# A change to a kernel

A Trainium2 kernel in raw Bass. Each change is traced through the code before it is run; then its result is given, and at the end why.

## The inputs

From the reference program:

~~~python
D_MODEL = 1024
BATCH = 1
SEQ = 256
DEPTH = 2
GRID_W = 64
CTX_LEN = 256
N_EVEN = (DEPTH + 1) // 2
N_ODD = DEPTH // 2
N_MOD = 6
A_HEAD_DIM = 64
A_WIDTH = D_MODEL // 2
A_HEADS = A_WIDTH // A_HEAD_DIM
DECAY_RANK = 64
ICLR_RANK = 64
GATE_RANK = 128
DECAY_SCALE = math.exp(-0.5)
GN_EPS = 64e-5
A_PROJ = 3 * A_WIDTH + 2 * DECAY_RANK + 2 * ICLR_RANK + GATE_RANK
A_SPLITS = (A_WIDTH, 2 * A_WIDTH, 3 * A_WIDTH,
            3 * A_WIDTH + DECAY_RANK, 3 * A_WIDTH + 2 * DECAY_RANK,
            3 * A_WIDTH + 2 * DECAY_RANK + ICLR_RANK, 3 * A_WIDTH + 2 * DECAY_RANK + 2 * ICLR_RANK)
B_WIDTH = D_MODEL // 2
B_BLOCK_DIM = 64
B_BLOCKS = B_WIDTH // B_BLOCK_DIM
CONV_W = 4
LRU_C = 8.0
EVEN_PROJ = A_PROJ + 2 * B_WIDTH
EVEN_MIX = A_WIDTH + B_WIDTH
C_QK_DIM = 64
C_V_DIM = 2 * C_QK_DIM
C_HEADS = D_MODEL // C_V_DIM
C_WIDTH = C_HEADS * C_V_DIM
Q_BLOCK = 128
ROPE_BASE = 10000.0
N_KEYS = 128
N_EXPERTS = N_KEYS * N_KEYS
PEER_HEADS = 8
PEER_QDIM = 256
~~~

The reference program's inputs, by name, type and shape:

~~~text
x: float32 [1, 256, 1024]
c: float32 [1, 1024]
ctx: float32 [1, 256, 1024]
c_ctx: float32 [1024]
w_mod: float32 [2, 1024, 6144]
b_mod: float32 [2, 6144]
even_w_in: float32 [1, 1024, 2944]
even_mu: float32 [1, 1920]
even_w_out: float32 [1, 1024, 1024]
rwkv_w0: float32 [1, 2, 512]
rwkv_w_up: float32 [1, 2, 64, 512]
rwkv_a0: float32 [1, 2, 512]
rwkv_a_up: float32 [1, 2, 64, 512]
rwkv_g_up: float32 [1, 128, 512]
rwkv_k_k: float32 [1, 512]
rwkv_k_a: float32 [1, 512]
rwkv_r_k: float32 [1, 8, 64]
rwkv_ln_w: float32 [1, 512]
rwkv_ln_b: float32 [1, 512]
lru_conv_w: float32 [1, 4, 512]
lru_conv_b: float32 [1, 512]
lru_wa: float32 [1, 2, 8, 64, 64]
lru_ba: float32 [1, 2, 512]
lru_wx: float32 [1, 2, 8, 64, 64]
lru_bx: float32 [1, 2, 512]
lru_lam: float32 [1, 2, 512]
attn_w_qkv: float32 [1, 1024, 3072]
attn_q_g: float32 [1, 64]
attn_k_g: float32 [1, 64]
attn_lam_q1: float32 [1, 64]
attn_lam_k1: float32 [1, 64]
attn_lam_q2: float32 [1, 64]
attn_lam_k2: float32 [1, 64]
attn_sub_g: float32 [1, 128]
attn_w_o: float32 [1, 1024, 1024]
peer_w_q: float32 [2, 1024, 2048]
peer_keys: float32 [2, 2, 128, 128]
peer_u: float32 [2, 16384, 1024]
peer_v: float32 [2, 16384, 1024]
~~~

## The kernel

This version passes the check below. Parts that the changes do not touch are left out, as marked.

~~~python
import math
from contextlib import ExitStack
import numpy as np
import concourse.bass as bass
from concourse import mybir
F32 = mybir.dt.float32
U32 = mybir.dt.uint32
ALU = mybir.AluOpType
ACT = mybir.ActivationFunctionType
AX = mybir.AxisListType.X
P = 128
D = 1024
KD = D // P
TILES = 4
TOK = TILES * P
SEG = TOK // 2
HEADS = 8
HD = 64
AW = HEADS * HD
# ... lines 20 to 23 left out
MOD_CHUNKS = 6 * D // 512
FIRST_CHUNKS = 2 * D // 512
GROUPS = 4
# ... lines 27 to 37 left out
TOPK = 16
NKEYS = 128
LAM_INIT = 0.8 - 0.6 * math.exp(-0.3)
# ... lines 41 to 43 left out
    def __init__(self, eng, sem):
        self.eng, self.sem, self.n = eng, sem, 0
# ... lines 46 to 51 left out
    def __init__(self, nc, psum=True):
        self.nc, self.stack, self.handles = nc, ExitStack(), []
        Phase.made += 1
        if psum:
            self.ps = self.stack.enter_context(nc.psum_tensor(f"psum_{Phase.made}", [P, 8, 512], F32))
    def sb(self, name, shape, dt=F32):
        return self.stack.enter_context(self.nc.sbuf_tensor(f"{name}_{Phase.made}", shape, dt))
    def sems(self, *names):
        new = [self.nc.alloc_semaphore(f"{n}_{Phase.made}") for n in names]
        self.handles += new
        return new
# ... lines 63 to 101 left out
def modulation(nc, a, ident, X, scol, sel, z, zT, wring, spare, modcol, load_next):
    HALVES, RING = 2 * FIRST_CHUNKS, MOD_RING
# ... lines 104 to 110 left out
        scolz = spare[:, 2, 0:32 * KD].rearrange("p (k c) -> p k c", k=KD)
        ss = ph.sb("ss", [P, TILES])
        ps = ph.ps
        c_in, sel_in, b_in, scol_zero, scol_done, tanh_done, half_done, silu_done, part_mm, acc_done, sums_mm, row_done, col_mm, col_done = ph.sems(
            "c_in", "sel_in", "b_in", "scol_zero", "scol_done", "tanh_done", "half_done", "silu_done", "part_mm", "acc_done", "sums_mm", "row_done", "col_mm", "col_done")
# ... lines 116 to 239 left out
def shift_scale_act(nc, modcol, layer, zT, source, ks, segs, done=None):
# ... lines 241 to 249 left out
def groups(nc, bank, scol, weight, ks):
    for i, k in enumerate(ks):
        g = 32 * (k % GROUPS)
        m = nc.tensor.matmul(bank[g:g + 32], scol[:, k], weight[:, i], start=(k < GROUPS), stop=(k >= KD - GROUPS))
    return m
LRU_CHUNKS = [(0, c) for c in range(FIRST_CHUNKS, MOD_CHUNKS)]
LATE_CHUNKS = MOD_CHUNKS - FIRST_CHUNKS
def keep_busy(nc, bank, ident, rhs, count):
    for _ in range(count):
        nc.tensor.matmul(bank, ident, rhs, start=True, stop=True)
# ... lines 260 to 262 left out
def plus_one(n):
    return 1.0 if n // 2 in (SCALE1, SCALE2) else 0.0
def row_of(mod, layer, seg, part):
    return mod[layer, seg, part * D:(part + 1) * D].partition_broadcast(P)
def project_and_recur(nc, a, ident, zT, paR, rkv, kk, low, xb, gateF, wmod, wmod_in, wring, w_in, gw, gcol, gate_in,
                      yT, mod, scol, sel, rows, row_out):
    RING, PADS, BANKS, SEGW, SLOTS, HALF_RING = IN_RING, 3, 3, SEG + 4, len(row_out), 2
    CONVS, FIRST_A, UNITS = 4, IN_CHUNKS - A_CHUNKS, 8
# ... lines 271 to 275 left out
    with Phase(nc) as ph:
# ... lines 277 to 287 left out
        scolz = ph.sb("scolz", [P, KD, 32])
# ... lines 289 to 293 left out
        ps = ph.ps
        turn_mm, turned, ss_done, std_done = ph.sems("turn_mm", "turned", "ss_done", "std_done")
        c_in, mm_done, evac_done, pad_used, own, zero_done = ph.sems(
            "c_in", "mm_done", "evac_done", "pad_used", "prj_dve", "zero_done")
        scol_zero, scol_ready, part_mm, acc_done, sums_mm, row_done = ph.sems(
            "scol_zero", "scol_ready", "part_mm", "acc_done", "sums_mm", "row_done")
# ... lines 300 to 303 left out
        with nc.Block() as block:
# ... lines 305 to 387 left out
            def _(act):
                act.wait_ge(zero_done, 1)
                def evacuate(i):
# ... lines 391 to 397 left out
                    bank = ps[:, i % BANKS].rearrange("p (s t) -> p s t", s=2)
# ... lines 399 to 538 left out
def rwkv_scan(nc, a, ident, low, rkv, kk, O, KT, rows_out):
    UNITS = [(0, 0), (1, 1), (0, 1), (1, 0), (0, 2), (1, 3), (0, 3), (1, 2)]
    NU = len(UNITS)
# ... lines 542 to 544 left out
    with Phase(nc) as ph:
# ... lines 546 to 571 left out
        X = ph.sb("X", [P, HEADS, HD])
# ... lines 573 to 579 left out
        ps = ph.ps
# ... lines 581 to 605 left out
        with nc.Block() as block:
# ... lines 607 to 615 left out
            def _(pe):
# ... lines 617 to 623 left out
                def sums(n):
# ... lines 625 to 646 left out
                def scores(n, side, banks, ready, pair):
                    for h in (2 * pair, 2 * pair + 1):
                        i = 2 * (h // 4) + h % 2
                        m = nc.tensor.matmul(ps[:, banks[i], place(h):place(h) + 256], side[half(h), n % 2, pair], qrF[half(h), n % 2, pair],
                                             start=True, stop=True)
                        if pair % 2:
                            m.then_inc(ready, 1)
# ... lines 654 to 778 left out
            def _(act):
# ... lines 780 to 789 left out
                def sums(n):
# ... lines 791 to 811 left out
                for d in range(2):
                    rows = slice(HD * d, HD * d + HD)
# ... lines 814 to 895 left out
            def _(dve):
# ... lines 897 to 931 left out
                for n, (d, t) in enumerate(UNITS):
# ... lines 933 to 948 left out
                    def turn_off_blocks(g):
                        dve.wait_ge(y_done, 2 * (LEVELS * n + LEVELS - 2) + g + 1)
                        for lo in (0, HD):
                            at = lambda x: slice(lo + x.start, lo + x.stop)
# ... lines 953 to 1013 left out
def rwkv_finish(nc, a, ident, low, rkv, O, KT, yT, modcol, scol, sel):
    with Phase(nc) as ph:
        rows = ph.sb("rows", [P, 2, AW])
# ... lines 1017 to 1026 left out
        scolz = ph.sb("scolz", [P, KD, 32])
# ... lines 1028 to 1030 left out
        scol_zero, scol_ready, o_read, part_mm, acc_done, rsum_mm, rsum_done, row_done, b_in, col_mm, col_done, row_own = ph.sems(
            "scol_zero", "scol_ready", "o_read", "part_mm", "acc_done", "rsum_mm", "rsum_done", "row_done", "b_in", "col_mm", "col_done", "row_own")
        ps = ph.ps
        shift_in, sq_done, sum_done, gt_done = ph.sems("shift_in", "sq_done", "sum_done", "gt_done")
        c_in, th_done, sg_done, o_mm, g_mm, var_done, std_done, rk_done, bonus_done, tr_mm, ev_done, own, pool_own = ph.sems(
# ... lines 1036 to 1149 left out
def out_and_experts(nc, a, layer, ident, tiles, weight, yT, X, mod, home, ahead=None, after=None):
    RING, DIAGS, AHEAD = 8, 4, 2
    NT = len(tiles)
# ... lines 1153 to 1159 left out
    NU = len(tiles) * HEADS
    SEGS = sorted({t // 2 for t in tiles})
    seg_of = lambda i: SEGS.index(tiles[i] // 2)
    col = lambda i: slice(P * (tiles[i] % NT), P * (tiles[i] % NT) + P)
    PROJ_BANK = lambda i: 4 + 2 * (i % 2)
    HALF = P // 2
    upper, lower = slice(0, HALF), slice(HALF, P)
# ... lines 1167 to 1169 left out
    with Phase(nc) as ph:
        h, scores, ring, w_q, bc, hcur, gate, sums, qT = home
        hT = yT
        keys = ph.sb("keys", [P, 2, NKEYS])
# ... lines 1174 to 1184 left out
        at = ph.sb("at", [P, 2, TOPK], U32)
# ... lines 1186 to 1200 left out
        ps = ph.ps
        q_mm, q_done, s_mm, s_done = ph.sems("q_mm", "q_done", "s_mm", "s_done")
        k_in, wf_in, wq0_in, wq1_in, g2_in = ph.sems("k_in", "wf_in", "wq0_in", "wq1_in", "g2_in")
        g1_in, bc_in = ph.sems("g1_first", "g1_second"), ph.sems("bc_first", "bc_second")
        wq_in = (wq0_in, wq1_in)
        w_in = ahead[1] if ahead else ph.sems(*[f"wout_in{k}" for k in range(KD)])
        proj_mm, ps_read, x_done, ss_done, mean_done, std_done, h_done, tr_mm, ev_done, table_done, out_own = ph.sems(
            "proj_mm", "ps_read", "x_done", "ss_done", "mean_done", "std_done", "h_done", "tr_mm", "ev_done", "table_done", "out_own")
        (c_in, routed, max_done, exp_done, dot_done, gelu_done, diag_done, mm_done, out_done, h_ready, added, route_own, unit_own,
         tile_own, pad_done) = ph.sems(
            "c_in", "routed", "max_done", "exp_done", "dot_done", "gelu_done", "diag_done", "mm_done", "out_done", "h_ready", "added",
            "route_own", "unit_own", "tile_own", "pad_done")
        row_in = ph.sems(*[f"row_in{i}" for i in range(RING)])
# ... lines 1214 to 1220 stand in the diff
                if not ahead:
                    for k in range(KD):
                        sp.dma_start(w_out[k], weight[:, k]).then_inc(w_in[k], 16)
                for i, seg in enumerate(SEGS):
                    sp.dma_start(gate[:, i], row_of(mod, layer, seg, GATE1)).then_inc(g1_in[i], 16)
                    for j, part in enumerate((SHIFT2, SCALE2)):
                        sp.dma_start(bc[:, j, i], row_of(mod, layer, seg, part)).then_inc(bc_in[i], 16)
                    if i == 0:
                        for m in range(2):
                            sp.dma_start(w_q[:, m], a["w_q"][layer, m]).then_inc(wq_in[m], 16)
                        sp.dma_start(keys[:], a["keys"][:, layer]).then_inc(k_in, 16)
                        for m in range(2):
# ... lines 1233 to 1238 stand in the diff
                    sp.wait_ge(q_mm, 2 if c < 2 * AHEAD + 2 else c - 1)
                    sp.dma_start(w_q[:, c % 2], a["w_q"][layer, c % (2 * HEADS)]).then_inc(wq_in[c % 2], 16)
                if after:
                    nxt.sync(sp)
            @block.gpsimd
            def _(pool):
                for n in range(NU):
                    pool.wait_ge(routed, n + 1)
                    for j in range(TOPK):
                        s = n * TOPK + j
                        if s == RING - 1:
                            pool.wait_ge(q_mm, 2 * AHEAD)
# ... lines 1251 to 1258 left out
            def _(act):
# ... lines 1260 to 1279 left out
                def unit(n, slot, t0=0):
                    for j in range(TOPK):
                        if n_is_last(n):
                            nxt.scalar_row(act, (n - LAST) * TOPK + j)
                        if j == EXP_AT and n_routes(n):
                            act.wait_ge(max_done, n + 2)
                            nc.scalar.activation(ex[:], best[:], ACT.Exp, bias=nmax[:], accum_out=total[:]).then_inc(exp_done, 1)
                        if slot is not None and j in Q_COPY_AT:
                            copy_query(slot, Q_COPY_AT.index(j), t0)
                        act.wait_ge(dot_done, n * TOPK + j + 1)
# ... lines 1290 to 1292 left out
                def n_is_last(n):
                    return after is not None and isinstance(n, int) and n >= LAST
                def n_routes(n):
# ... lines 1296 to 1305 stand in the diff
                    nc.scalar.activation(sums[upper, 0:512], ps[upper, 0], ACT.Copy)
                    nc.scalar.activation(sums[upper, 512:D], ps[lower, 0], ACT.Copy)
                    nc.scalar.activation(sums[lower, 0:512], ps[lower, 1], ACT.Copy)
                    nc.scalar.activation(sums[lower, 512:D], ps[upper, 1], ACT.Copy).then_inc(out_done, 1)
                def root(i):
                    act.wait_ge(x_done, i + 1)
                    nc.scalar.activation(h[:, i], X[:, tiles[i]], ACT.Square, accum_out=ss[:, i:i + 1]).then_inc(ss_done, 1)
                    act.wait_ge(mean_done, i + 1)
                    nc.scalar.activation(ss[:, i:i + 1], ss[:, i:i + 1], ACT.Sqrt).then_inc(std_done, 1)
# ... lines 1315 to 1356 left out
                if NT > 2:
                    with act.Fori(1, NT - 1) as t:
                        with act.Fori(0, HEADS) as hd:
                            unit(t * HEADS + hd, None)
                        tile_end(t)
# ... lines 1362 to 1373 stand in the diff
                def query(slot, m, t0, lo, hi):
# ... lines 1375 to 1380 left out
                    if hi == KD:
                        i.then_inc(q_mm, 1)
                def score(slot, m, t0):
                    pe.wait_ge(q_done, slot * 2 + m + 1)
                    pe.wait_ge(s_done, slot * 2 + m - 1)
# ... lines 1386 to 1481 left out
            def _(dve):
# ... lines 1483 to 1566 left out
                def unit(i, n, scored=None):
# ... lines 1568 to 1572 left out
                    for j in range(TOPK):
# ... lines 1574 to 1578 left out
                        nc.vector.tensor_tensor_reduce(u, u, hcur[:], 1.0, 0.0, ALU.mult, ALU.add,
                                                       dots[:, j:j + 1]).then_inc(dot_done, 1)
# ... lines 1581 to 1584 left out
                        if isinstance(n, int) and after and n >= LAST:
                            if n == LAST and j == ADD_AT:
                                add(i - 1)
                            nxt.vector_row(dve, (n - LAST) * TOPK + j)
                    make_diag(n, TOPK - 2, step)
                    make_diag(n, TOPK - 1, step)
                    dve.wait_ge(diag_done, n * TOPK + TOPK)
# ... lines 1592 to 1601 stand in the diff
                        unit(0, 0, 2 * AHEAD)
                    if after and i == NT - 1:
                        for n in range(LAST, NU):
# ... lines 1605 to 1611 left out
                add(NT - 1)
                if after:
                    nxt.vector_end(dve)
class NextProjection:
    CHUNKS = (2, 3, 0, 1, 4, 5)
# ... lines 1617 to 1628 stand in the diff
        held = flat[:, tiles[-1] * D:(tiles[-1] + 1) * D]
        self.rope = held[:, 0:4 * HD].rearrange("p (t b n) -> p t b n", t=2, b=2)
        self.tabs = held[:, 4 * HD:12 * HD].rearrange("p (s t b n) -> p s t b n", s=2, t=2, b=2)
        self.w = [h_w[:, 2 * D * i:2 * D * (i + 1)].rearrange("p (k n) -> p k n", k=GROUPS) for i in range(self.W_SLOTS)]
        self.w_ring = [ring[:, i].rearrange("p (k n) -> p k n", k=GROUPS) for i in range(8)]
        self.z = h_w[:, 6 * D:7 * D]
        self.sq = h_w[:, 6 * D:7 * D].rearrange("p (b n) -> p b n", b=2)
        self.nat = h_w[:, 7 * D:8 * D].rearrange("p (b n) -> p b n", b=2)
        self.t1, self.t2 = v[:, tiles[-1], 0:512], v[:, tiles[-1], 512:D]
# ... lines 1638 to 1643 stand in the diff
         self.head_done, self.v_done, self.fold_own, self.rope_own, self.late_zero, self.late_scol, self.late_mm, self.late_ev, self.late_done, self.late_own) = ph.sems(
            "rope_in", "gain_in", "half_mm", "group_mm", "z_sq", "z_mean", "z_std", "z_root", "z_done", "z_mm", "z_ev",
            "z_ev2", "sq_done", "red_done", "mean2_done", "std2_done", "root2_done", "nat_done", "turned_done", "head_mm",
            "head_done", "v_done", "fold_own", "rope_own", "late_zero", "late_scol", "late_part_mm", "late_ev", "late_half_done", "late_own")
        self.w_in = ph.sems(*[f"w_next_in{i}" for i in range(self.W_SLOTS)])
        self.tail_in = ph.sems(*[f"w_tail_in{i}" for i in range(5)])
        self.late_in = ph.sems(*[f"w_late_in{i}" for i in range(len(self.LATE_SLOTS))])
        self.groups = []
# ... lines 1652 to 1662 left out
        for n, c in enumerate(self.CHUNKS):
            last = 0
            for i, g in enumerate(self.of_chunk[n]):
                last = max(last + 1, ends[g] + 4)
# ... lines 1667 to 1678 left out
    def bank(self, g):
# ... lines 1680 to 1685 left out
    def sync(self, sp):
        a = self.a
        sp.wait_ge(self.q_mm, 2 * (HEADS + 2))
        sp.dma_start(self.rope, a["c_rope"]).then_inc(self.rope_in, 16)
        sp.dma_start(self.gain[:], a["qk_g"]).then_inc(self.gain_in, 16)
        sp.wait_ge(self.h_ready, TILES)
        for n in range(2 * len(self.CHUNKS)):
# ... lines 1693 to 1696 left out
                else:
                    sp.wait_ge(self.group_mm, self.of_chunk[used // 2][-1] + 1)
# ... lines 1699 to 1706 stand in the diff
        return by_pe[i], sum(1 for x in by_pe if x == by_pe[i])
    def late_slot(self, chunk, half):
        i = self.LATE_ORDER.index((chunk, half))
        return i, self.w_ring[self.LATE_SLOTS[i % len(self.LATE_SLOTS)]], i % len(self.LATE_SLOTS), 16 * (i // len(self.LATE_SLOTS) + 1)
    def gpsimd(self, pool):
        rows = TILES * HEADS * TOPK
        for i, (chunk, half) in enumerate(self.LATE_ORDER):
            if i < len(self.LATE_SLOTS):
                pool.wait_ge(self.mm_done, self.diags + rows - 8 + self.LATE_SLOTS[i] + 1)
            else:
                by_pe, count = self.late_before(i - len(self.LATE_SLOTS))
                pool.wait_ge(self.late_mm if by_pe else self.late_done, count)
            _, slot, s, _ = self.late_slot(chunk, half)
            pool.dma_start(slot, self.a["w_mod"][1, FIRST_CHUNKS + chunk, :, GROUPS * half:GROUPS * half + GROUPS]).then_inc(self.late_in[s], 16)
    def turn_z(self, pe, i, banks):
        pe.wait_ge(self.z_done, i + 1)
        for k in range(KD):
            m = self.nc.tensor.transpose(self.ps[:, banks[k // 4], (k % 4) * P:(k % 4) * P + P], self.z[:, k * P:(k + 1) * P], self.ident[:])
        m.then_inc(self.z_mm, 1)
# ... lines 1726 to 1764 left out
    def late_groups(self, pe, chunk, bank):
        for half in range(2):
            _, w, s, landed = self.late_slot(chunk, half)
            pe.wait_ge(self.late_in[s], landed)
            groups(self.nc, self.ps[:, bank], self.scolz, w, range(GROUPS * half, GROUPS * half + GROUPS)).then_inc(self.late_mm, 1)
    def tensor_end(self, pe):
        last = self.tiles[-1]
        for r in range(HEADS * TOPK, self.last_row + 1):
            self.tensor_row(pe, r)
# ... lines 1774 to 1781 stand in the diff
            if c == 5:
                pe.wait_ge(self.late_ev, 1)
            for k in range(KD):
# ... lines 1785 to 1787 left out
                else:
                    at = {(2, 0): 0, (2, 1): 1, (3, 0): 2, (3, 1): 3, (4, 0): 4}[c, half]
                    w = self.w_ring[at]
                    if k % 4 == 0:
                        pe.wait_ge(self.tail_in[at], 16)
                ins = self.nc.tensor.matmul(self.ps[:, bank], self.zT[:, last, k], w[:, k % 4], start=(k == 0), stop=(k == KD - 1))
            ins.then_inc(self.group_mm, 1)
# ... lines 1795 to 1801 stand in the diff
    def square_z(self, act, i):
# ... lines 1803 to 1805 left out
        self.nc.scalar.activation(out, self.X[:, self.tiles[i]], ACT.Square, accum_out=self.ss[:, i:i + 1]).then_inc(self.z_sq, 1)
    def root_z(self, act, which, n):
        act.wait_ge(self.z_mean, n)
        self.nc.scalar.activation(self.ss[:, which], self.ss[:, which], ACT.Sqrt).then_inc(self.z_std, 1)
    def make_z(self, act, i, n):
# ... lines 1811 to 1813 left out
        self.nc.scalar.activation(self.z, self.X[:, self.tiles[i]], ACT.Identity, scale=self.ss[:, i:i + 1]).then_inc(self.z_done, 1)
# ... lines 1815 to 1843 left out
    def scalar_row(self, act, r):
# ... lines 1845 to 1873 left out
        if r - 6 in self.scale_at:
            g = self.scale_at[r - 6]
            self.keep_heads(act, self.order(g), self.bank(g), self.groups[g][1], self.groups[g][2])
        if r in self.copy_at:
            g = self.copy_at[r]
            self.keep_values(act, g, self.bank(g), self.groups[g][1], self.groups[g][2])
# ... lines 1880 to 1885 stand in the diff
    def scalar_end(self, act):
        last, q0 = self.tiles[-1], len(self.heads_of)
        act.wait_ge(self.added, 4)
# ... lines 1889 to 1897 stand in the diff
                self.keep_values(act, g, b, c, last)
# ... lines 1899 to 1902 left out
                self.scale_heads(act, q, 5 + c - 2, b, range(HEADS))
# ... lines 1904 to 1910 stand in the diff
        dve.wait_ge(self.z_sq, n)
# ... lines 1912 to 1916 left out
        tt = self.nc.vector.tensor_tensor
# ... lines 1918 to 1939 left out
        tt, group = self.nc.vector.tensor_tensor, lambda x: x.rearrange("p (g d) -> p g d", d=HD)
# ... lines 1941 to 1988 left out
    def add_half(self, dve, chunk, half):
        i, w, s, landed = self.late_slot(chunk, half)
        dve.wait_ge(self.late_in[s], landed)
        step = 3 * (self.late_before(i)[1] - 1)
# ... lines 1993 to 2002 left out
        ins.then_inc(self.late_done, 1)
        dve.wait_ge(self.late_done, self.late_before(i)[1])
    def vector_end(self, dve):
        last, q0 = self.tiles[-1], len(self.heads_of)
        by_dve = [x for x in self.LATE_ORDER if x[0] >= self.PE_LATE]
        dve.wait_ge(self.added, 4)
        self.mean_z(dve, slice(3, 4), 4)
        self.invert_z(dve, slice(3, 4), 2)
        self.add_half(dve, *by_dve[0])
        dve.wait_ge(self.z_mm, 4)
        for k in range(4, KD):
            ins = self.nc.vector.tensor_scalar(self.zT[:, last, k], self.ps[:, 3, (k - 4) * P:(k - 3) * P], self.modcol[:, 1, 1, k, last // 2:last // 2 + 1],
# ... lines 2015 to 2024 stand in the diff
            self.invert_heads(dve, q, q + 1, 5 + n)
# ... lines 2026 to 2032 stand in the diff
    PART = 2 * D
    with Phase(nc) as ph:
        lams = ph.sb("lams", [P, 4, HD])
        sub_g = ph.sb("sub_g", [P, P])
        lp = ph.sb("lp", [P, 2, HD])
        ls = ph.sb("ls", [P, 2])
        nlam = ph.sb("nlam", [P, 1])
# ... lines 2040 to 2043 left out
        late_b = space[:, 3 * PART:3 * PART + D].rearrange("p (j n) -> p j n", n=512)
        late_row = space[:, 3 * PART + D:4 * PART].rearrange("p (j n) -> p j n", n=512)
        nmax = ph.sb("nmax", [P, 2, 2])
        tot = ph.sb("tot", [P, 2, 2])
        inv = ph.sb("inv", [P, 2, 2])
# ... lines 2049 to 2054 stand in the diff
        ones_done, late_mm, late_done, lb_in, late_out = ph.sems("ones_done", "late_mm", "late_done", "lb_in", "late_out")
        c_in, ls_done, lam_exp, s_mm, max_done, exp_done, a_done, at_mm, at_done, pv_mm, sq_done, o_done, var_done, std_done, on_done, ot_mm, ot_done, own = ph.sems(
            "c_in", "ls_done", "lam_exp", "s_mm", "max_done", "exp_done", "a_done", "at_mm", "at_done",
            "pv_mm", "sq_done", "o_done", "var_done", "std_done", "on_done", "ot_mm", "ot_done", "att_dve")
        pair = lambda u: slice(2 * (u % DEEP), 2 * (u % DEEP) + 2)
        with nc.Block() as block:
# ... lines 2061 to 2075 stand in the diff
                    h, t = u // 2, u % 2
                    if u >= DEEP:
                        pe.wait_ge(exp_done, 2 * (u - DEEP + 1))
                    for m in range(2):
                        rows = slice(HD * m, HD * m + HD)
                        i = nc.tensor.matmul(ps[:, 2 * (u % DEEP) + m], qT[rows, h, t * P:(t + 1) * P], kT[rows, h], start=True, stop=True)
                    i.then_inc(s_mm, 1)
                def values(u):
# ... lines 2084 to 2086 left out
                        pe.wait_ge(o_done, u)
                    for k in range(TILES):
# ... lines 2089 to 2116 stand in the diff
                        m = nc.tensor.transpose(ps[:, g, c * P:(c + 1) * P], o[:, g // 2, 4 * (g % 2) + c], ident[:])
# ... lines 2118 to 2125 stand in the diff
                    act.wait_ge(max_done, u + 1)
                    for m in range(2):
                        nc.scalar.activation(E[:, u % 2, m], ps[:, 2 * (u % DEEP) + m], ACT.Exp, scale=SCALE,
                                             bias=nmax[:, u % 2, m:m + 1], accum_out=tot[:, u % 2, m:m + 1]).then_inc(exp_done, 1)
                def squares(u):
                    act.wait_ge(pv_mm, u + 1)
                    if u >= 2:
# ... lines 2133 to 2143 stand in the diff
                    nc.scalar.activation(aT[:, u % 2].rearrange("p k t -> p (k t)"), ps[:, TURN], ACT.Copy).then_inc(at_done, 1)
                squares(NU - 1)
                act.wait_ge(var_done, 1)
                nc.scalar.activation(ss[:], ss[:], ACT.Sqrt).then_inc(std_done, 1)
                for g in range(4):
                    act.wait_ge(ot_mm, g + 1)
                    half = 4 * (g % 2)
                    nc.scalar.activation(oT[:, half:half + 4, (g // 2) * P:(g // 2 + 1) * P],
                                         ps[:, g].rearrange("p (c t) -> p c t", c=4), ACT.Copy).then_inc(ot_done, 1)
            @block.vector
            def _(dve):
# ... lines 2155 to 2166 stand in the diff
                    step(nc.vector.tensor_reduce(nm, ps[:, pair(u)], AX, ALU.max))
                    nc.vector.tensor_scalar(nm, nm, -SCALE, None, ALU.mult).then_inc(max_done, 1)
# ... lines 2169 to 2184 stand in the diff
                    if u >= 2:
                        dve.wait_ge(at_mm, u - 1)
                    if u >= 2:
                        dve.wait_ge(o_done, u - 1)
# ... lines 2189 to 2194 stand in the diff
                        copy_out(u - 1)
                copy_out(NU - 1)
                nc.vector.tensor_scalar(ss[:], ss[:], 1.0 / P, RMS_EPS, ALU.mult, ALU.add).then_inc(var_done, 1)
                dve.wait_ge(std_done, 1)
                step(nc.vector.reciprocal(ss[:], ss[:]))
                step(nc.vector.tensor_scalar(ss[:], ss[:], 1.0 - LAM_INIT, None, ALU.mult))
# ... lines 2201 to 2206 stand in the diff
        def sb(stack, name, shape):
            return stack.enter_context(nc.sbuf_tensor(name, shape, F32))
        ident = sb(ctx, "ident", [P, P])
        X = sb(ctx, "X", [P, TILES, D])
        scol = sb(ctx, "scol", [P, KD, 2])
        sel = sb(ctx, "sel", [P, 2])
        modcol = sb(ctx, "modcol", [P, 2, 2, KD, 2])
        wmod_in = [nc.alloc_semaphore(f"wmod1_in{i}") for i in range(MOD_RING)]
        latents = [2, 3]
        with ExitStack() as layer:
            yT = sb(layer, "yT", [P, KD, TOK])
# ... lines 2218 to 2247 left out
            bc_v, h_w = sb(layer, "bc_v", [P, 4 * D]), sb(layer, "h_w", [P, 8 * D])
            ring_, gate_acc = sb(layer, "ring", [P, 16 * D]), sb(layer, "gate_acc", [P, 4 * D])
            gate = gate_acc[:, 0:2 * D].rearrange("p (s d) -> p s d", s=2)
            sums, hcur = gate_acc[:, 2 * D:3 * D], gate_acc[:, 3 * D:4 * D]
            ring = ring_[:].rearrange("p (r d) -> p r d", d=2 * D)
# ... lines 2253 to 2256 left out
            qT = scores_qk[:, 0:2 * D].rearrange("p (h t) -> p h t", h=HEADS)
            kT = scores_qk[:, 2 * D:6 * D].rearrange("p (h t) -> p h t", h=HEADS)
            v = bc_v[:].rearrange("p (t d) -> p t d", t=TILES)
            mod_acc = gate_acc[:].rearrange("p (c n) -> p c n", n=512)
            def after(ph, *shared):
                return NextProjection(nc, a, ident, ph, yT, X, h_w, qT, kT, v, modcol, scol, mod_acc, MIX_ORDER, *shared)
# ... lines 2263 to 2276 stand in the diff
        stored, = ph.sems("stored")
        with nc.Block() as block:
            @block.sync
            def _(sp):
                for t in range(2):
                    sp.dma_start(out[0, t * P:(t + 1) * P], X[:, 2 + t]).then_inc(stored, 16)
                sp.wait_ge(stored, 32)
def arrays(v):
    c = np.ascontiguousarray
    chunks = lambda w, n: c(w.reshape(KD, P, w.shape[-1] // n, n).transpose(2, 1, 0, 3))
    rows = lambda w: c(w.reshape(KD, P, D).transpose(1, 0, 2))
# ... lines 2288 to 2290 left out
    for g, w in enumerate((v["lru_wa"][0], v["lru_wx"][0])):
        for b in range(8):
            at = (b % 2) * HD
# ... lines 2294 to 2335 left out
~~~

## The check

Each version is built for the chip and then run in the instruction-level simulator with its race detector on. The run must end, and the outputs must be finite and agree with the reference within bounds. A version can fail by a data race, a semaphore race, a deadlock, NaN or inf, wrong values, a read of memory that it has not written, or a refusal by the build. The simulator fills memory that was never written with NaN and refuses most reads of bytes that still belong to an earlier tile. The race detector takes semaphore waits and drains, with what follows from them, as order. Queue order serves between TensorE's matmuls and transposes, except in the row-tile case below; on another engine it does not order a compute instruction's write after an earlier compute instruction's read, whatever the distance. It also counts as data races, when nothing orders them, two engines on one PSUM bank and 32-partition quadrant, reads included; two matmuls from different row tiles of one tiling mode into one bank and quadrant; and two Pool instructions in which different Q7 cores both read or both write the same 16 partitions, the cores being counted from each operand's start partition. A wait on an engine's compute instruction covers its earlier compute instructions. Most reads of SBUF or PSUM bytes last written under another tensor's name are refused, padding included.

## Change 1, to the kernel above

~~~diff
--- before.py
+++ after.py
@@ -1214,7 +1214,7 @@
         eyes_done, = ph.sems("eyes_done")
         LAST = (NT - 1) * HEADS if after else NU
         if after:
-            nxt = after(ph, mm_done, added, h_ready, q_mm, s_done, keys, ring, DIAGS)
+            nxt = after(ph, mm_done, added, h_ready, q_mm, s_done, keys, ring, DIAGS, row_in)
         with nc.Block() as block:
             @block.sync
             def _(sp):
@@ -1233,6 +1233,8 @@
                             sp.dma_start(w_f[:, m], a["w_q"][layer, 2 + m]).then_inc(wf_in, 16)
                         sp.dma_start(iota[:], a["c_iota"]).then_inc(c_in, 16)
                 sp.wait_ge(x_done, NT)
+                if ahead:
+                    sp.wait_ge(ahead[2], 32)
                 for i, seg in enumerate(SEGS):
                     sp.dma_start(gate[:, i], row_of(mod, layer, seg, GATE2)).then_inc(g2_in, 16)
                 for c in range(2 * AHEAD, 2 * (HEADS + AHEAD)):
@@ -1296,10 +1298,9 @@
                     return not (n_is_last(n) and n == NU - 1)
                 def next_h(i):
                     nc.scalar.activation(hcur[:].unsqueeze(1), h[:, bass.ds(i, 1)], ACT.Copy).then_inc(h_ready, 1)
-                def tile_end(i, last=False):
-                    if not last:
-                        act.wait_ge(dot_done, (i + 1) * (HEADS * TOPK))
-                        next_h(i + 1)
+                def tile_end(i):
+                    act.wait_ge(dot_done, (i + 1) * (HEADS * TOPK))
+                    next_h(i + 1)
                     act.wait_ge(mm_done, (i + 1) * (HEADS * TOPK) + DIAGS)
                     if not (isinstance(i, int) and i == 0):
                         act.wait_ge(added, i)
@@ -1362,12 +1363,10 @@
                 if not after:
                     with act.Fori((NT - 1) * HEADS, NU) as n:
                         unit(n, None)
-                    tile_end(NT - 1, last=True)
                 else:
                     for n in range(LAST, NU):
                         unit(n, None)
                     nxt.scalar_left(act)
-                    tile_end(NT - 1, last=True)
                     nxt.scalar_end(act)
             @block.tensor
             def _(pe):
@@ -1592,10 +1591,19 @@
                 def add(i):
                     dve.sem_clear(tile_own)
                     tstep = Chain(dve, tile_own)
-                    dve.wait_ge(out_done, i + 1)
                     if i == 0:
                         dve.wait_ge(g2_in, 16 * len(SEGS))
-                    tstep(tt(sums[:], sums[:], gate[:, seg_of(i)], ALU.mult))
+                    if i == NT - 1:
+                        g = gate[:, seg_of(i)]
+                        dve.wait_ge(added, i)
+                        dve.wait_ge(mm_done, NU * TOPK + DIAGS)
+                        tt(sums[upper, 0:512], ps[upper, 0], g[upper, 0:512], ALU.mult)
+                        tt(sums[upper, 512:D], ps[lower, 0], g[lower, 512:D], ALU.mult)
+                        tt(sums[lower, 0:512], ps[lower, 1], g[lower, 0:512], ALU.mult)
+                        tstep(tt(sums[lower, 512:D], ps[upper, 1], g[upper, 512:D], ALU.mult))
+                    else:
+                        dve.wait_ge(out_done, i + 1)
+                        tstep(tt(sums[:], sums[:], gate[:, seg_of(i)], ALU.mult))
                     tt(X[:, tiles[i]], X[:, tiles[i]], sums[:], ALU.add).then_inc(added, 1)
                 for i in range(NT):
                     if i == 0:
@@ -1617,12 +1625,12 @@
     LAST_CHUNKS = (5, 2, 3, 4)
     Z_AT, MM_AT, MM_END = 9, 16, 124
     W_SLOTS, LATE_SLOTS = 3, (5, 6, 7)
-    PE_LATE = 3
-    LATE_ORDER = ((0, 0), (0, 1), (3, 0), (1, 0), (1, 1), (3, 1), (4, 0), (2, 0), (2, 1), (4, 1), (5, 0), (5, 1), (6, 0), (6, 1), (7, 0), (7, 1))
-    def __init__(self, nc, a, ident, ph, yT, X, h_w, qT, kT, v, modcol, scol, mod_acc, tiles, mm_done, added, h_ready, q_mm, s_done, keys, ring, diags):
+    PE_LATE = 2
+    LATE_ORDER = ((0, 0), (0, 1), (2, 0), (2, 1), (3, 0), (1, 0), (3, 1), (1, 1), (4, 0), (4, 1), (5, 0), (5, 1))
+    def __init__(self, nc, a, ident, ph, yT, X, h_w, qT, kT, v, modcol, scol, mod_acc, tiles, mm_done, added, h_ready, q_mm, s_done, keys, ring, diags, row_in):
         self.nc, self.a, self.ident, self.ps, self.X = nc, a, ident, ph.ps, X
         self.qT, self.kT, self.v, self.modcol, self.scol, self.mod_acc = qT, kT, v, modcol, scol, mod_acc
-        self.tiles, self.ring, self.diags = tiles, ring, diags
+        self.tiles, self.ring, self.diags, self.row_in = tiles, ring, diags, row_in
         self.mm_done, self.added, self.h_ready, self.q_mm, self.s_done = mm_done, added, h_ready, q_mm, s_done
         flat = yT[:].rearrange("p k n -> p (k n)")
         self.zT = flat.rearrange("p (t k n) -> p t k n", t=TILES, k=KD)
@@ -1638,6 +1646,8 @@
         self.scolz = keys[:].rearrange("p m n -> p (m n)").rearrange("p (k c) -> p k c", k=KD)
         self.gain = ph.sb("gain", [P, 2, HD])
         self.ss = ph.sb("ssz", [P, TILES])
+        self.junk = ph.sb("junk", [P, 1])
+        self.table_done, = ph.sems("sqrt_table_done")
         self.ssq = ph.sb("ssq", [P, 12, HEADS])
         (self.rope_in, self.gain_in, self.half_mm, self.group_mm, self.z_sq, self.z_mean, self.z_std, self.z_root, self.z_done, self.z_mm, self.z_ev,
          self.z_ev2, self.sq_done, self.red_done, self.mean_done, self.std_done, self.root_done, self.nat_done, self.turned_done, self.head_mm,
@@ -1699,8 +1709,11 @@
             k0 = GROUPS * (n % 2)
             sp.dma_start(self.w[n % self.W_SLOTS], a["w_qkv"][self.CHUNKS[n // 2], :, k0:k0 + GROUPS]).then_inc(self.w_in[n % self.W_SLOTS], 16)
         rows = TILES * HEADS * TOPK
+        sp.wait_ge(self.row_in[-1], 16 * (rows // len(self.row_in)))
         for i, (c, half) in enumerate(((2, 0), (2, 1), (3, 0), (3, 1), (4, 0))):
             sp.wait_ge(self.mm_done, self.diags + rows - 8 + i + 1)
+            if i == 2:
+                sp.wait_ge(self.late_in[1], 16)
             sp.dma_start(self.w_ring[i], a["w_qkv"][c, :, GROUPS * half:GROUPS * half + GROUPS]).then_inc(self.tail_in[i], 16)
     def late_before(self, i):
         by_pe = [x[0] < self.PE_LATE for x in self.LATE_ORDER[:i + 1]]
@@ -1774,8 +1787,9 @@
         pe.wait_ge(self.late_scol, 1)
         pe.wait_ge(self.head_done, len(self.heads_of))
         pe.wait_ge(self.v_done, 6)
+        keep_busy(self.nc, self.ps[:, 5], self.ident[:], self.X[:, 0, 0:512], 4)
+        self.turn_z(pe, 3, (2, 3))
         self.late_groups(pe, 0, 4)
-        self.turn_z(pe, 3, (2, 3))
         pe.wait_ge(self.z_ev, 4)
         pe.wait_ge(self.z_ev2, 1)
         for i, (g, c, bank) in enumerate(self.tail):
@@ -1795,7 +1809,6 @@
             if c == 5:
                 self.late_groups(pe, 1, 2)
             if c == 3:
-                self.late_groups(pe, 2, 3)
                 self.turn_heads(pe, len(self.heads_of), self.ps[:, self.tail[1][2]])
             if c == 4:
                 self.turn_heads(pe, len(self.heads_of) + 1, self.ps[:, self.tail[2][2]])
@@ -1880,6 +1893,7 @@
     def scalar_left(self, act):
         for r in range(HEADS * TOPK, self.last_row + 1):
             self.scalar_row(act, r)
+        self.nc.scalar.activation(self.junk[:], self.ident[:, 0:1], ACT.Sqrt).then_inc(self.table_done, 1)
     def late_copy(self, act, chunk, bank):
         act.wait_ge(self.late_mm, 2 * chunk + 2)
         self.nc.scalar.activation(self.mod_acc[:, chunk], self.ps[:, bank], ACT.Copy).then_inc(self.late_ev, 1)
@@ -1889,9 +1903,9 @@
         self.square_z(act, 3)
         self.root_z(act, slice(3, 4), 2)
         self.make_z(act, 3, 2)
-        self.late_copy(act, 0, 4)
         act.wait_ge(self.z_mm, 4)
         self.scaled_z(act, 3, range(4), (2, 3)).then_inc(self.z_ev, 1)
+        self.late_copy(act, 0, 4)
         for i, (g, c, bank) in enumerate(self.tail):
             b = self.ps[:, bank]
             if c >= 4:
@@ -1904,7 +1918,6 @@
             if c == 5:
                 self.late_copy(act, 1, 2)
             if c == 3:
-                self.late_copy(act, 2, 3)
                 self.keep_heads(act, q0, self.ps[:, self.tail[1][2]], 2, last)
         self.keep_heads(act, q0 + 1, self.ps[:, self.tail[2][2]], 3, last)
     def mean_z(self, dve, which, n):
@@ -2015,10 +2028,10 @@
                                                self.modcol[:, 1, 0, k, last // 2:last // 2 + 1], ALU.mult, ALU.add)
         ins.then_inc(self.z_ev2, 1)
         at = 1
-        for n in range(2):
-            for x in by_dve[at:at + 2 - n]:
+        for n, count in enumerate((3, 2)):
+            for x in by_dve[at:at + count]:
                 self.add_half(dve, *x)
-            at += 2 - n
+            at += count
             q = q0 + n
             self.reduce_heads(dve, q)
             self.mean_heads(dve, q, q + 1)
@@ -2026,7 +2039,7 @@
             self.gain_heads(dve, q)
         for x in by_dve[at:]:
             self.add_half(dve, *x)
-def attention(nc, a, ident, qT, kT, v, oT, mod, mod_acc, w_o, w_o_in, space):
+def attention(nc, a, ident, qT, kT, v, oT, mod, mod_acc, scol, gate2_out, w_o, w_o_in, space):
     NU = 2 * HEADS
     SCALE = HD ** -0.5
     DEEP, TURN, OUT = 3, 6, 7
@@ -2049,6 +2062,10 @@
         sq = ph.sb("sq", [P, 2, P])
         ss = ph.sb("ss", [P, 2, HEADS])
         ones = ph.sb("ones", [P, 32])
+        scolz = ph.sb("scolz", [P, KD, 32])
+        w_late = [space[:, 4 * PART + PART * i:4 * PART + PART * (i + 1)].rearrange("p (k n) -> p k n", k=GROUPS) for i in range(4)]
+        w_late_in = ph.sems(*[f"w_late_in{i}" for i in range(4)])
+        sub_in, scol_zero, scol_ready, part_mm, part_done = ph.sems("sub_g_in", "scol_zero", "scol_ready", "part_mm", "part_done")
         rows_at = lambda x: x[2 * D:6 * D].rearrange("(j g n) -> g j n", g=GROUPS, n=512)
         one_done, = ph.sems("one_done")
         ps = ph.ps
@@ -2061,15 +2078,21 @@
             @block.sync
             def _(sp):
                 sp.dma_start(lams[:], a["lams"]).then_inc(c_in, 16)
-                sp.dma_start(sub_g[:], a["sub_g"]).then_inc(c_in, 16)
                 for g in range(GROUPS):
                     sp.dma_start(late_b[32 * g:32 * g + 32], rows_at(a["b_mod"][0, 1])[g].partition_broadcast(32)).then_inc(lb_in, 16)
+                sp.dma_start(sub_g[:], a["sub_g"]).then_inc(sub_in, 16)
+                for i in range(4):
+                    sp.dma_start(w_late[i], a["w_mod"][1, MOD_CHUNKS - 2 + i // 2, :, GROUPS * (i % 2):GROUPS * (i % 2) + GROUPS]).then_inc(w_late_in[i], 16)
                 for k in range(KD):
                     sp.dma_start(w_o[:, k], a["w_o"][:, k]).then_inc(w_o_in[k], 16)
-                sp.wait_ge(late_done, LATE_CHUNKS // GROUPS)
+                sp.wait_ge(late_done, 2)
                 for g in range(GROUPS):
-                    sp.dma_start(rows_at(mod[1, 1])[g], late_row[32 * g:32 * g + 1]).then_inc(late_out, 16)
+                    n = 2 if g < 2 else 1
+                    sp.dma_start(rows_at(mod[1, 1])[g, 0:n], late_row[32 * g:32 * g + 1, 0:n]).then_inc(late_out, 16)
                 sp.wait_ge(late_out, 16 * GROUPS)
+                sp.wait_ge(late_done, 3)
+                for g in range(2, GROUPS):
+                    sp.dma_start(rows_at(mod[1, 1])[g, 1:2], late_row[32 * g:32 * g + 1, 1:2]).then_inc(gate2_out, 16)
             @block.tensor
             def _(pe):
                 def scores(u):
@@ -2089,28 +2112,40 @@
                         m = nc.tensor.matmul(ps[:, OUT, 0:P], aT[:, u % 2, k], v[:, k, h * P:(h + 1) * P],
                                              start=(k == 0), stop=(k == TILES - 1))
                     m.then_inc(pv_mm, 1)
-                def late(j):
-                    for g in range(GROUPS):
-                        m = nc.tensor.matmul(ps[32 * g:32 * g + 32, 6 + j], ones[:], mod_acc[:, GROUPS * j + g], start=True, stop=True)
+                def late(bank, chunks):
+                    for c in chunks:
+                        g = c % GROUPS
+                        m = nc.tensor.matmul(ps[32 * g:32 * g + 32, bank], ones[:], mod_acc[:, c], start=True, stop=True)
                     m.then_inc(late_mm, 1)
                 scores(0)
                 scores(1)
                 pe.wait_ge(ones_done, 1)
-                for j in range(LATE_CHUNKS // GROUPS):
-                    late(j)
-                pe.wait_ge(late_done, LATE_CHUNKS // GROUPS)
+                late(4, range(4))
+                late(5, range(4, 6))
                 for u in range(NU):
-                    if u + 2 < NU:
+                    if u >= 1 and u + 2 < NU:
                         scores(u + 2)
                     if u >= 1:
                         values(u - 1)
+                    if u == NU - 2:
+                        pe.wait_ge(exp_done, 2 * (NU - 2))
+                        pe.wait_ge(scol_ready, 1)
+                        for i in range(4):
+                            pe.wait_ge(w_late_in[i], 16)
+                            groups(nc, ps[:, 2 * ((NU - 3) % DEEP) + i // 2], scolz, w_late[i],
+                                   range(GROUPS * (i % 2), GROUPS * (i % 2) + GROUPS)).then_inc(part_mm, 1)
                     pe.wait_ge(a_done, u + 1)
                     if u >= 1:
                         pe.wait_ge(at_done, u)
                     for k in range(TILES):
                         m = nc.tensor.transpose(ps[:, TURN, k * P:(k + 1) * P], A[:, u % 2, k * P:(k + 1) * P], ident[:])
                     m.then_inc(at_mm, 1)
+                    if u == 0:
+                        pe.wait_ge(late_done, 2)
+                        scores(2)
                 values(NU - 1)
+                pe.wait_ge(part_done, 2)
+                late(5, range(6, 8))
                 for g in range(4):
                     pe.wait_ge(on_done, g // 2 + 1)
                     for c in range(4):
@@ -2118,8 +2153,6 @@
                     m.then_inc(ot_mm, 1)
             @block.scalar
             def _(act):
-                act.wait_ge(ls_done, 1)
-                nc.scalar.activation(ls[:], ls[:], ACT.Exp).then_inc(lam_exp, 1)
                 def softmax(u):
                     if u >= 2:
                         act.wait_ge(a_done, u - 1)
@@ -2133,11 +2166,17 @@
                         act.wait_ge(sq_done, u - 1)
                     nc.scalar.activation(sq[:, u % 2], ps[:, OUT, 0:P], ACT.Square, scale=inv[:, u % 2, 0:1], accum_out=ss[:, u % 2, u // 2:u // 2 + 1]).then_inc(sq_done, 1)
                 softmax(0)
+                act.wait_ge(ls_done, 1)
+                nc.scalar.activation(ls[:], ls[:], ACT.Exp).then_inc(lam_exp, 1)
                 for u in range(NU):
                     if u + 1 < NU:
                         softmax(u + 1)
                     if u >= 1:
                         squares(u - 1)
+                    if u == NU - 1:
+                        for c in range(2):
+                            act.wait_ge(part_mm, 2 * c + 2)
+                            nc.scalar.activation(mod_acc[:, 6 + c], ps[:, 2 * ((NU - 3) % DEEP) + c], ACT.Copy).then_inc(part_done, 1)
                     act.wait_ge(at_mm, u + 1)
                     if u >= 2:
                         act.wait_ge(pv_mm, u - 1)
@@ -2155,12 +2194,7 @@
                 step = Chain(dve, own)
                 tt = nc.vector.tensor_tensor
                 nc.vector.memset(ones[:], 1.0).then_inc(ones_done, 1)
-                dve.wait_ge(c_in, 32)
-                step(tt(lp[:], lams[:, 0:4:2], lams[:, 1:4:2], ALU.mult))
-                nc.vector.tensor_reduce(ls[:], lp[:], AX, ALU.add).then_inc(ls_done, 1)
-                dve.wait_ge(lam_exp, 1)
-                step(tt(nlam[:], ls[:, 1:2], ls[:, 0:1], ALU.subtract))
-                step(nc.vector.tensor_scalar(nlam[:], nlam[:], -LAM_INIT, None, ALU.add))
+                nc.vector.memset(scolz[:], 0.0).then_inc(scol_zero, 1)
                 def maxima(u):
                     nm = nmax[:, u % 2]
                     dve.wait_ge(s_mm, u + 1)
@@ -2169,16 +2203,23 @@
                 def copy_out(u):
                     dve.wait_ge(sq_done, u + 1)
                     nc.vector.scalar_tensor_tensor(o[:, u % 2, u // 2], ps[:, OUT, 0:P], inv[:, u % 2, 0:1], sub_g[:], ALU.mult, ALU.mult).then_inc(o_done, 1)
-                dve.wait_ge(lb_in, 16 * GROUPS)
-                for g in range(LATE_CHUNKS):
-                    if plus_one(FIRST_CHUNKS + g):
-                        b = late_b[32 * (g % GROUPS):32 * (g % GROUPS) + 32, g // GROUPS]
-                        step(nc.vector.tensor_scalar(b, b, plus_one(FIRST_CHUNKS + g), None, ALU.add))
-                for j in range(LATE_CHUNKS // GROUPS):
-                    dve.wait_ge(late_mm, j + 1)
-                    tt(late_row[:, j], ps[:, 6 + j], late_b[:, j], ALU.add).then_inc(late_done, 1)
+                def late_rows():
+                    dve.wait_ge(lb_in, 16 * GROUPS)
+                    for g in range(LATE_CHUNKS):
+                        if plus_one(FIRST_CHUNKS + g):
+                            b = late_b[32 * (g % GROUPS):32 * (g % GROUPS) + 32, g // GROUPS]
+                            step(nc.vector.tensor_scalar(b, b, plus_one(FIRST_CHUNKS + g), None, ALU.add))
+                    dve.wait_ge(late_mm, 2)
+                    tt(late_row[:, 0], ps[:, 4], late_b[:, 0], ALU.add).then_inc(late_done, 1)
+                    tt(late_row[0:HD, 1], ps[0:HD, 5], late_b[0:HD, 1], ALU.add).then_inc(late_done, 1)
                 maxima(0)
                 maxima(1)
+                dve.wait_ge(c_in, 16)
+                step(tt(lp[:], lams[:, 0:4:2], lams[:, 1:4:2], ALU.mult))
+                nc.vector.tensor_reduce(ls[:], lp[:], AX, ALU.add).then_inc(ls_done, 1)
+                dve.wait_ge(lam_exp, 1)
+                step(tt(nlam[:], ls[:, 1:2], ls[:, 0:1], ALU.subtract))
+                step(nc.vector.tensor_scalar(nlam[:], nlam[:], -LAM_INIT, None, ALU.add))
                 for u in range(NU):
                     b = u % 2
                     dve.wait_ge(exp_done, 2 * u + 2)
@@ -2189,6 +2230,11 @@
                     step(nc.vector.reciprocal(inv[:, b], tot[:, b]))
                     step(nc.vector.tensor_scalar(inv[:, b, 1:2], inv[:, b, 1:2], tot[:, b, 0:1], nlam[:], ALU.mult, ALU.mult))
                     nc.vector.scalar_tensor_tensor(A[:, b], E[:, b, 1], inv[:, b, 1:2], E[:, b, 0], ALU.mult, ALU.add).then_inc(a_done, 1)
+                    if u == 0:
+                        late_rows()
+                        dve.wait_ge(scol_zero, 1)
+                        nc.vector.tensor_copy(scolz[:, :, 0:1], scol[:, :, 1:2]).then_inc(scol_ready, 1)
+                        dve.wait_ge(sub_in, 16)
                     if u + 2 < NU:
                         maxima(u + 2)
                     if u >= 1:
@@ -2201,6 +2247,8 @@
                 dve.wait_ge(o_done, NU)
                 for t in range(2):
                     tt(o[:, t], o[:, t], ss[:, t].unsqueeze(2).broadcast_to([P, HEADS, P]), ALU.mult).then_inc(on_done, 1)
+                dve.wait_ge(late_mm, 3)
+                tt(late_row[HD:P, 1], ps[HD:P, 5], late_b[HD:P, 1], ALU.add).then_inc(late_done, 1)
 def build(nc, a, out):
     mod = nc.dram_tensor("modulation_rows", [2, 2, 6 * D], F32, kind="Internal").ap()
     with ExitStack() as ctx:
@@ -2263,14 +2311,15 @@
             out_and_experts(nc, a, 0, ident, MIX_ORDER, a["w_out"], yT, X, mod, first, after=after)
             oT = yT[:, :, 0:SEG]
             w_o = h_w[:].rearrange("p (k d) -> p k d", k=KD)
+            gate2_out = nc.alloc_semaphore("gate2_out")
             w_o_in = [nc.alloc_semaphore(f"w_o_in{k}") for k in range(KD)]
-            attention(nc, a, ident, qT, kT, v, oT, mod, mod_acc, w_o, w_o_in, ring_[:])
+            attention(nc, a, ident, qT, kT, v, oT, mod, mod_acc, scol, gate2_out, w_o, w_o_in, ring_[:])
             n_scores = (2 * HEADS + 1) * 2 * NKEYS
             second = (scores_qk[:, n_scores:n_scores + 2 * D].rearrange("p (t d) -> p t d", t=2),
                       scores_qk[:, 0:n_scores].rearrange("p (u s n) -> p u s n", s=2, n=NKEYS), ring,
                       wq_view(scores_qk[:, n_scores + 2 * D:n_scores + 4 * D]), bc_v[:, 0:2 * D].rearrange("p (j s d) -> p j s d", j=2, s=1), hcur, gate, sums,
                       bc_v[:, 2 * D:2 * D + 2 * SEG].rearrange("p (m n) -> p m n", m=2))
-            out_and_experts(nc, a, 1, ident, latents, a["w_o"], oT, X, mod, second, ahead=(w_o, w_o_in))
+            out_and_experts(nc, a, 1, ident, latents, a["w_o"], oT, X, mod, second, ahead=(w_o, w_o_in, gate2_out))
         store(nc, X, out)
 def store(nc, X, out):
     with Phase(nc) as ph:
~~~

### Trace

1. The diff, in order.
   - `out_and_experts`: passes `row_in` on; SP adds `sp.wait_ge(ahead[2], 32)` before the GATE2 loads.
   - ACT: `tile_end` loses its last-tile form, so ACT no longer evacuates banks 0 and 1 for the last tile.
   - DVE: `add(NT-1)` multiplies banks 0 and 1 by the gate straight into `sums`.
   - `NextProjection`: `PE_LATE` 3 to 2, 12 entries in `LATE_ORDER`, new `junk` and `table_done`, two SP waits, `keep_busy` on bank 5, `turn_z` before `late_groups(0, 4)`, chunk 2 moved to DVE, DVE counts (3, 2).
   - `attention`: late chunks 6 and 7 computed here (`w_late`, `scolz`, banks 2/3, then bank 5), late rows through banks 4/5, `sub_in`, and final row stores on `gate2_out`, waited for in the next phase.

2. `add(NT-1)`. Did ACT's removed waits matter? They were mm_done `(i+1)*128+DIAGS` and `added >= i`. DVE now has `dve.wait_ge(added, i)` and `dve.wait_ge(mm_done, NU * TOPK + DIAGS)`, the same numbers. The fourth product is chained, and a wait on it covers the three before. Each product has one PSUM input and one SBUF input, fp32, which VectorE accepts; two SBUF inputs in different quadrants do not arise. ACT's `scalar_end` still starts on `added, 4`, so `late_copy` into `mod_acc` (the gate's bytes) stays after the add.

3. Late ring order. Entries: 0 (0,0), 1 (0,1), 2 (2,0), 3 (2,1), 4 (3,0), 5 (1,0), 6 (3,1), 7 (1,1), 8 (4,0), 9 (4,1), 10 (5,0), 11 (5,1), in slots i%3. Pool waits for entries 3 to 11: late_mm 1, late_mm 2, late_done 1, 2, 3, late_mm 3, late_done 4, late_mm 4, late_done 5. Can these form a cycle? DVE takes (2,0) early, then (2,1), (3,0), (3,1) before its head reduction. PE's chunk 1 needs (1,1), hence late_done 3, which is (3,0), whose load waits for late_mm 2; DVE reaches it after `z_mm` 4, which PE gives before chunk 0. (4,0) needs late_mm 3, given by (1,0). The eight DVE halves split 1+3+2+2. No cycle.

4. SP's new waits. `row_in[-1]` receives 512/8 = 64 DMAs, so 1024 is its final value. `late_in[1] >= 16` comes from entry 1; entry 4's increment to the same semaphore is issued only after late_mm 2, after PE has seen 16. These hold SP back and cannot be met by another increment.

5. `keep_busy` reads `X[:, 0]` and writes bank 5. Its place follows the `head_done` and `v_done` waits, and tail products come after `z_ev`. The order of tiles and the early bank list are left out; the printed lines give no conflict. `junk` is written once from `ident`, and nothing waits on it.

6. `PE`: `turn_z` into banks 2 and 3, then chunk 0 into bank 4. ACT matches: `scaled_z`, then `late_copy(0, 4)`. The c == 5 tail still has `pe.wait_ge(self.late_ev, 1)`, and bank 2 is reused for chunk 1 after `z_ev` 4. Consistent.

7. Attention, start. Scores 0 and 1 use banks 0 to 3; `late(4, range(4))` and `late(5, range(4, 6))` use 4 and 5. Scores(2) needs 4 and 5: PE does `pe.wait_ge(late_done, 2)` first, after transposing u = 0. DVE gives these at u = 0 in `late_rows()`, before `maxima(2)`, so neither side blocks the other. `c_in` now has one DMA and a wait of 16; `sub_g` has `sub_in` before its first use in `copy_out`.

8. Attention, u = 14. PE waits exp_done 28, so unit 13 is out of its pair, 13%3 = 1, banks 2 and 3; the next owner would be unit 16, which does not exist. `groups` fills 8 k's over four column tiles, starts for k < 4. ACT copies at u = 15 after part_mm 2 and 4. PE then waits part_done 2 and writes bank 5, partitions 64 to 127. Bank 5 last held unit 14, read by exps which precede those ACT copies in ACT's order. Final transposes reuse banks 2 and 3 after part_done. DVE's last add waits late_mm 3. Values are in place: chunks 10 and 11 are GATE2, groups 2 and 3 at j = 1.

9. SBUF bytes: `w_late` is `space` columns 8D to 16D, ring slots 4 to 7, apart from late_b/late_row in slot 3. `scolz` adds 1 KiB, and the phase's total cannot be formed from the print.

10. The stores across the phase boundary. The last two DMAs read `late_row[32 * g:32 * g + 1, 1:2]` for g = 2, 3 and increment `gate2_out`. SP's program ends there without a wait; the old code waited for all row stores. Their source is `space[:, 3*PART+D:4*PART]`, columns 7D+512 to 8D of `ring_`.
    Who writes those bytes next? In the next phase `ring` is the same tensor in slots of 2D; slot 3 is columns 6D to 8D. Pool fills it with the gather for s = 3.

11. Is that gather behind `gate2_out`? The only wait is SP's `sp.wait_ge(ahead[2], 32)`, which follows `x_done` and precedes GATE2 and the w_q loads from c = 4. The gather for s = 3 waits only `pool.wait_ge(routed, n + 1)`; the `q_mm` wait applies to s == 7. Routing head 0 needs queries from the first w_q loads, keys and iota, all issued before the `gate2_out` wait. GATE2 is first needed in `add(0)`, after tile 0. So no printed chain leads from the stores' completion to the gather in slot 3.

12. Could queue order close it? DVE waits for gate and bias DMAs later on SP's queue; the Trainium skill's DMA page states that completion is not FIFO per issuing engine, and that only the full semaphore count shows a DMA finished, but also that within one queue of one SDMA engine an earlier descriptor has finished reading when a later one completes, so this is left open. An engine barrier at the phase end would not show it; that code is left out, as are the DVE routing lines.

13. Weighing. Banks, counts and the late ring close. The GATE2 data itself is ordered by the 32 count. What stays open is slot 3: a Pool gather overwriting bytes that the outstanding `late_row` stores read. By time the stores are probably long finished, but no order is shown. The forecast is a data race between those two DMAs, with the hidden phase exit or hidden routing waits as the main way it might pass.

Verdict before the run: it fails with a data race (chance of passing: 45 in 100).

### Result

The version passed the check. It also gave the right result on a Trainium2 chip.

## Why change 1 passed

A near version failed with a semaphore race:

~~~text
SemaphoreRace: DVE (I-15871) waits for semaphore $138 c_in_6 >= 16, which can be met by SP (I-15369) (incremented it to 16) and also by SP (I-15374) (incremented it to 32): on hardware the wait may pass after either.
~~~

From that version to this one:

~~~diff
--- before.py
+++ after.py
@@ -2066,5 +2066,5 @@
         w_late = [space[:, 4 * PART + PART * i:4 * PART + PART * (i + 1)].rearrange("p (k n) -> p k n", k=GROUPS) for i in range(4)]
         w_late_in = ph.sems(*[f"w_late_in{i}" for i in range(4)])
-        scol_zero, scol_ready, part_mm, part_done = ph.sems("scol_zero", "scol_ready", "part_mm", "part_done")
+        sub_in, scol_zero, scol_ready, part_mm, part_done = ph.sems("sub_g_in", "scol_zero", "scol_ready", "part_mm", "part_done")
         rows_at = lambda x: x[2 * D:6 * D].rearrange("(j g n) -> g j n", g=GROUPS, n=512)
         one_done, = ph.sems("one_done")
@@ -2081,5 +2081,5 @@
                 for g in range(GROUPS):
                     sp.dma_start(late_b[32 * g:32 * g + 32], rows_at(a["b_mod"][0, 1])[g].partition_broadcast(32)).then_inc(lb_in, 16)
-                sp.dma_start(sub_g[:], a["sub_g"]).then_inc(c_in, 16)
+                sp.dma_start(sub_g[:], a["sub_g"]).then_inc(sub_in, 16)
                 for i in range(4):
                     sp.dma_start(w_late[i], a["w_mod"][1, MOD_CHUNKS - 2 + i // 2, :, GROUPS * (i % 2):GROUPS * (i % 2) + GROUPS]).then_inc(w_late_in[i], 16)
@@ -2235,5 +2235,5 @@
                         dve.wait_ge(scol_zero, 1)
                         nc.vector.tensor_copy(scolz[:, :, 0:1], scol[:, :, 1:2]).then_inc(scol_ready, 1)
-                        dve.wait_ge(c_in, 32)
+                        dve.wait_ge(sub_in, 16)
                     if u + 2 < NU:
                         maxima(u + 2)
~~~

The place that the near version broke is the start of `attention`, where the wait for `lams` is separated from the wait for `sub_g`. `dve.wait_ge(c_in, 16)` must mean that `lams` has landed. It does so because `c_in` now gets a single DMA, while `sub_g` has its own semaphore: `.then_inc(sub_in, 16)`, with `dve.wait_ge(sub_in, 16)` ahead of the first `copy_out`.

The near version put both DMAs on `c_in` and waited for 16, later for 32. Its message names the fault: the wait for `c_in_6 >= 16` can be met by SP (I-15369) and also by SP (I-15374). These are the `lams` and `sub_g` loads, the only DMAs on `c_in` in `attention`; the four `late_b` loads between them fit the two instruction numbers. No wait orders the second load's increment after the first's.

The deciding rule is in the message. The Trainium skill's DMA page gives the cause: one DMA's engines finish independently, completion is not FIFO per issuing engine, and a count shared by two DMAs in flight can be filled by the later one. DVE could then read `lams` before it landed. On a chip that harm is not run.

The earlier kernel also shared `c_in`, but its only printed wait was `dve.wait_ge(c_in, 32)`, the full total, before any read.

The trace in hindsight. Step 13 went wrong. Steps 10 and 11 quoted the last row stores on `gate2_out` and found no printed chain from them to the Pool gather into slot 3, which is true of the print; step 13 turned that into a forecast of a race. The detector reported none, so an order exists or the accesses do not meet as supposed. The printed lines do not show which. The forecast race is therefore not shown in the passing version.

Step 12 also said that a barrier at the phase end "would not show it", without its code.

Step 7 reached the deciding place and closed it rightly: "`c_in` now has one DMA and a wait of 16". It did not say why one DMA matters, which the two `dma_start` lines and the removed `c_in, 32` show. Step 4's reason holds: PE sees 16 before entry 4 is issued. The counts in steps 3 and 8 recount correctly.

To carry over. When a change splits one wait for two DMAs into an earlier partial wait and a later full one, check that each wait has its own semaphore, or that the second DMA's increment is ordered after the partial wait or after the first DMA's increment, since otherwise a partial count on a shared one does not say which DMA has landed.
